# A change to a kernel

A Trainium2 kernel in Tile. Each change is traced through the code before it is run; then its result is given, and at the end why.

## The reference

~~~python
import math
import jax, jax.numpy as jnp
from jax import lax
import numpy as np
D_MODEL = 1024
BATCH = 1
SEQ = 256
DEPTH = 2
CHUNK = 64
N_META = 16
SSM_WIDTH = D_MODEL // 2
SSM_GROUP = 16
N_SSM_GROUPS = SSM_WIDTH // SSM_GROUP
SSM_STATE = 64
HEAD_DIM = 64
ATTN_HEADS = (D_MODEL // 2) // HEAD_DIM
ATTN_WIDTH = ATTN_HEADS * HEAD_DIM
Q_BLOCK = 128
D_FF = 2816
N_BRANCH = 2
RMS_EPS = 1e-6
DT_MIN, DT_MAX = 1e-3, 1e-1
IN_WIDTH = SSM_WIDTH + 3 * ATTN_WIDTH + ATTN_HEADS + N_BRANCH * D_MODEL
kernel_name = "hybrid_s5_fox_macaron_meta"
def rmsnorm(x, g):
    xf = x.astype(jnp.float32)
    y = xf * lax.rsqrt(jnp.mean(xf * xf, axis=-1, keepdims=True) + RMS_EPS)
    return (y * g.astype(jnp.float32)).astype(x.dtype)
def swiglu(h, w_gate, w_up, w_down):
    return (jax.nn.silu(h @ w_gate) * (h @ w_up)) @ w_down
def _complex_combine(left, right):
    a1r, a1i, b1r, b1i = left
    a2r, a2i, b2r, b2i = right
    return (a2r * a1r - a2i * a1i,
            a2r * a1i + a2i * a1r,
            a2r * b1r - a2i * b1i + b2r,
            a2r * b1i + a2i * b1r + b2i)
def s5_mixer(u, a_re, a_im, log_dt, b_re, b_im, c_re, c_im, d_skip, w_glu):
    f32 = jnp.float32
    bsz, L, _ = u.shape
    ug = u.astype(f32).reshape(bsz, L, N_SSM_GROUPS, SSM_GROUP)
    dt = jnp.exp(log_dt.astype(f32))[:, None]
    lam_re = a_re.astype(f32)
    lam_im = a_im.astype(f32)
    mag = jnp.exp(lam_re * dt)
    ab_re = mag * jnp.cos(lam_im * dt)
    ab_im = mag * jnp.sin(lam_im * dt)
    den = lam_re * lam_re + lam_im * lam_im
    n_re = ab_re - 1.0
    coef_re = (n_re * lam_re + ab_im * lam_im) / den
    coef_im = (ab_im * lam_re - n_re * lam_im) / den
    bu_re = jnp.einsum('blgc,gpc->blgp', ug, b_re.astype(f32))
    bu_im = jnp.einsum('blgc,gpc->blgp', ug, b_im.astype(f32))
    bb_re = coef_re * bu_re - coef_im * bu_im
    bb_im = coef_re * bu_im + coef_im * bu_re
    a_r = jnp.broadcast_to(ab_re, bb_re.shape)
    a_i = jnp.broadcast_to(ab_im, bb_im.shape)
    _, _, h_re, h_im = lax.associative_scan(_complex_combine, (a_r, a_i, bb_re, bb_im), axis=1)
    y = (jnp.einsum('blgp,gcp->blgc', h_re, c_re.astype(f32))
         - jnp.einsum('blgp,gcp->blgc', h_im, c_im.astype(f32))
         + d_skip.astype(f32).reshape(N_SSM_GROUPS, SSM_GROUP) * ug)
    y = jax.nn.gelu(y.reshape(bsz, L, SSM_WIDTH)).astype(u.dtype)
    z = y @ w_glu
    return z[..., :SSM_WIDTH] * jax.nn.sigmoid(z[..., SSM_WIDTH:])
def forgetting_attention(q, k, v, f_logit):
    L = q.shape[1]
    log_f = jax.nn.log_sigmoid(f_logit.astype(jnp.float32))
    cum = jnp.cumsum(log_f, axis=1).transpose(0, 2, 1)
    scale = HEAD_DIM ** -0.5
    outs = []
    for start in range(0, L, Q_BLOCK):
        end = min(start + Q_BLOCK, L)
        qb = q[:, start:end]
        kb = k[:, :end]
        vb = v[:, :end]
        s = jnp.einsum('bqhd,bkhd->bhqk', qb, kb).astype(jnp.float32) * scale
        s = s + cum[:, :, start:end, None] - cum[:, :, None, :end]
        causal = jnp.arange(end)[None, :] <= jnp.arange(start, end)[:, None]
        s = jnp.where(causal, s, -jnp.inf)
        p = jax.nn.softmax(s, axis=-1)
        outs.append(jnp.einsum('bhqk,bkhd->bqhd', p.astype(v.dtype), vb))
    return jnp.concatenate(outs, axis=1)
def setup_inputs(seed: int = 0) -> dict:
    key = jax.random.key(seed)
    ks = iter(jax.random.split(key, 40))
    f32 = jnp.float32
    def nrm(shape, scale):
        return jax.random.normal(next(ks), shape, f32) * scale
    def gain(shape):
        return 1.0 + nrm(shape, 0.02)
    G, P, C = N_SSM_GROUPS, SSM_STATE, SSM_GROUP
    x = jax.random.normal(next(ks), (BATCH, SEQ, D_MODEL), f32)
    meta = nrm((N_META, D_MODEL), 1.0)
    g_ffn1 = gain((DEPTH, D_MODEL))
    w1_gate = nrm((DEPTH, D_MODEL, D_FF), D_MODEL ** -0.5)
    w1_up = nrm((DEPTH, D_MODEL, D_FF), D_MODEL ** -0.5)
    w1_down = nrm((DEPTH, D_FF, D_MODEL), D_FF ** -0.5)
    g_mix = gain((DEPTH, D_MODEL))
    w_in = nrm((DEPTH, D_MODEL, IN_WIDTH), D_MODEL ** -0.5)
    b_gate = nrm((DEPTH, N_BRANCH * D_MODEL), 0.02)
    b_f = 2.0 + nrm((DEPTH, ATTN_HEADS), 0.5)
    n_idx = jnp.arange(P, dtype=f32)
    ssm_a_re = -0.5 + nrm((DEPTH, G, P), 0.01)
    ssm_a_im = math.pi * n_idx + nrm((DEPTH, G, P), 0.01)
    ssm_log_dt = jax.random.uniform(next(ks), (DEPTH, G), f32,
                                    minval=math.log(DT_MIN), maxval=math.log(DT_MAX))
    ssm_b_re = nrm((DEPTH, G, P, C), (2.0 * C) ** -0.5)
    ssm_b_im = nrm((DEPTH, G, P, C), (2.0 * C) ** -0.5)
    ssm_c_re = nrm((DEPTH, G, C, P), (2.0 * P) ** -0.5 * 4.0)
    ssm_c_im = nrm((DEPTH, G, C, P), (2.0 * P) ** -0.5 * 4.0)
    ssm_d = nrm((DEPTH, SSM_WIDTH), 1.0)
    w_glu = nrm((DEPTH, SSM_WIDTH, 2 * SSM_WIDTH), SSM_WIDTH ** -0.5)
    w_br_a = nrm((DEPTH, SSM_WIDTH, D_MODEL), SSM_WIDTH ** -0.5)
    w_br_b = nrm((DEPTH, ATTN_WIDTH, D_MODEL), ATTN_WIDTH ** -0.5)
    w_o = nrm((DEPTH, D_MODEL, D_MODEL), D_MODEL ** -0.5)
    g_ffn2 = gain((DEPTH, D_MODEL))
    w2_gate = nrm((DEPTH, D_MODEL, D_FF), D_MODEL ** -0.5)
    w2_up = nrm((DEPTH, D_MODEL, D_FF), D_MODEL ** -0.5)
    w2_down = nrm((DEPTH, D_FF, D_MODEL), D_FF ** -0.5)
    g_final = gain((D_MODEL,))
    return {"x": x, "meta": meta,
            "g_ffn1": g_ffn1, "w1_gate": w1_gate, "w1_up": w1_up, "w1_down": w1_down,
            "g_mix": g_mix, "w_in": w_in, "b_gate": b_gate, "b_f": b_f,
            "ssm_a_re": ssm_a_re, "ssm_a_im": ssm_a_im, "ssm_log_dt": ssm_log_dt,
            "ssm_b_re": ssm_b_re, "ssm_b_im": ssm_b_im, "ssm_c_re": ssm_c_re, "ssm_c_im": ssm_c_im,
            "ssm_d": ssm_d, "w_glu": w_glu, "w_br_a": w_br_a, "w_br_b": w_br_b, "w_o": w_o,
            "g_ffn2": g_ffn2, "w2_gate": w2_gate, "w2_up": w2_up, "w2_down": w2_down,
            "g_final": g_final}
def reference(x, meta, g_ffn1, w1_gate, w1_up, w1_down, g_mix, w_in, b_gate, b_f,
              ssm_a_re, ssm_a_im, ssm_log_dt, ssm_b_re, ssm_b_im, ssm_c_re, ssm_c_im,
              ssm_d, w_glu, w_br_a, w_br_b, w_o, g_ffn2, w2_gate, w2_up, w2_down, g_final):
    bsz = x.shape[0]
    h = jnp.concatenate([jnp.broadcast_to(meta[None].astype(x.dtype), (bsz, N_META, D_MODEL)), x], axis=1)
    L = h.shape[1]
    o_u = 0
    o_q = o_u + SSM_WIDTH
    o_k = o_q + ATTN_WIDTH
    o_v = o_k + ATTN_WIDTH
    o_f = o_v + ATTN_WIDTH
    o_g = o_f + ATTN_HEADS
    for l in range(DEPTH):
        h = h + 0.5 * swiglu(rmsnorm(h, g_ffn1[l]), w1_gate[l], w1_up[l], w1_down[l])
        n = rmsnorm(h, g_mix[l])
        z = n @ w_in[l]
        u = z[..., o_u:o_q]
        q = z[..., o_q:o_k].reshape(bsz, L, ATTN_HEADS, HEAD_DIM)
        k = z[..., o_k:o_v].reshape(bsz, L, ATTN_HEADS, HEAD_DIM)
        v = z[..., o_v:o_f].reshape(bsz, L, ATTN_HEADS, HEAD_DIM)
        f_logit = z[..., o_f:o_g] + b_f[l]
        gates = jax.nn.sigmoid(z[..., o_g:] + b_gate[l])
        y_a = s5_mixer(u, ssm_a_re[l], ssm_a_im[l], ssm_log_dt[l], ssm_b_re[l], ssm_b_im[l],
                       ssm_c_re[l], ssm_c_im[l], ssm_d[l], w_glu[l])
        y_b = forgetting_attention(q, k, v, f_logit).reshape(bsz, L, ATTN_WIDTH)
        merged = gates[..., :D_MODEL] * (y_a @ w_br_a[l]) + gates[..., D_MODEL:] * (y_b @ w_br_b[l])
        h = h + merged @ w_o[l]
        h = h + 0.5 * swiglu(rmsnorm(h, g_ffn2[l]), w2_gate[l], w2_up[l], w2_down[l])
    return rmsnorm(h[:, N_META:], g_final)
_drawn_inputs = setup_inputs
def setup_inputs(seed=0):
    import zlib
    import numpy as np
    out = dict(_drawn_inputs(seed))
    spreads = {}
    factors = {'g_ffn1': 4.446,
     'g_mix': 5.09,
     'b_gate': 8.0,
     'ssm_a_re': 8.0,
     'g_ffn2': 5.161,
     'g_final': 2.793}
    for name, (base, spread) in spreads.items():
        noise = np.random.default_rng([zlib.crc32(name.encode()), seed]).standard_normal(out[name].shape)
        drawn = base * np.exp(spread * noise) if base else spread * noise
        out[name] = __import__('jax').numpy.asarray(drawn.astype(out[name].dtype))
    for name, factor in factors.items():
        out[name] = (out[name] * factor).astype(out[name].dtype)
    return out
~~~

## The kernel

This version passes the check below. Parts that the changes do not touch are left out, as marked.

~~~python
import numpy as np
import concourse.bacc as bacc
import concourse.bass as bass
import concourse.tile as tile
from concourse import bass_utils, mybir
F32 = mybir.dt.float32
F32R = mybir.dt.float32r
I32 = mybir.dt.int32
AF = mybir.ActivationFunctionType
ALU = mybir.AluOpType
AX = mybir.AxisListType
PSUM = bass.MemoryType.PSUM
P = 128
D = 1024
KD = D // P
SEQ = 256
NMETA = 16
T = SEQ + NMETA
DFF = 2816
NF = DFF // P
DEPTH = 2
HEADS = 8
HD = 64
NJ = 16
TS = T // 2
EPS = 1e-6
LEAD = 4
RAW = 4
SMALL = 200
FFN_BUDGET = 900.0
QKV_BUDGET = 1600.0
GATE_BUDGET = 3000.0
LATE_BUDGET = 2600.0
EARLY_B = 0
LATE_GATES = 16
MID = 6
WARM = 10
START = 8
BLOCK = 1024
MASKED = -float(2.0 ** 100)
O_U, O_Q, O_K, O_V, O_F, O_G = 0, 512, 1024, 1536, 2048, 2056
MAGIC = 12582912.0
TOKB = ((0, NMETA), (NMETA, P), (NMETA + P, P))
PCOL = {}
def _pcols():
    n = 0
    for name, w in (("g1", KD), ("gm", KD), ("g2", KD), ("bg", 16), ("bf", 1), ("d", 4)):
        for l in range(DEPTH):
            PCOL[name, l] = n
            n += w
    PCOL["gf", 0] = n
    n += KD
    for name in ("are", "aim", "ldt"):
        PCOL[name, 0] = n
        n += DEPTH * NJ
    return n
NPAR = _pcols()
C_L, C_R, C_SEL = 0, 3, 6
R_ID, R_MASK, R_MASK0 = 0, P, 2 * P
NCONST, NCONSTR = 14, 2 * P + NMETA
def layer_units():
    ffn = [KD * P] * (2 * NF) + [8 * P, 8 * P, 6 * P] * KD
    mix = [KD * P] * 4 + [KD * 32] + [KD * P] * 28 + [KD * P] * (4 + 4 + 4 + 8)
    return ffn + mix + ffn
def plan():
    units = layer_units() * DEPTH
    blocks, where, off = [], [], 0
    for i, w in enumerate(units):
        if i > 4 and blocks and blocks[-1][1] + w <= BLOCK:
            blocks[-1][1] += w
        else:
            blocks.append([off, w])
        where.append((len(blocks) - 1, blocks[-1][1] - w, w))
        off += w
    return blocks, where, off
BLOCKS, WHERE, NCOL = plan()
class Slots:
    def __init__(self, pool, tag, n, shape):
        self.pool, self.tag, self.shape = pool, tag, shape
        self.free, self.held, self.count = list(range(n)), {}, 0
    def take(self, dt=F32):
        i = self.free.pop(0)
        self.count += 1
        t = self.pool.tile(self.shape, dt, tag=f"{self.tag}{i}", name=f"{self.tag}{i}_{self.count}", bufs=1)
        self.held[id(t)] = (i, t)
        return t
    def give(self, *tiles):
        for t in tiles:
            self.free.append(self.held.pop(id(t))[0])
class Tiles:
    def __init__(self, slots, n, dt=F32):
        self.slots = slots
        self.t = [slots.take(dt) for _ in range((n + 3) // 4)]
    def __call__(self, i, n=1):
        t = self.t[i // 4]
        return t[:, i % 4] if n == 1 else t[:, i % 4 : i % 4 + n]
    def give(self):
        self.slots.give(*self.t)
class Weights:
    def __init__(self, nc, pool, dram):
        self.nc, self.pool, self.dram = nc, pool, dram
        self.raw, self.part = {}, {}
        self.nb = self.nh = self.nl = self.nu = 0
    def load(self):
        if self.nb >= len(BLOCKS):
            return
        off, w = BLOCKS[self.nb]
        t = self.pool.tile([P, BLOCK], F32, tag="raw", name=f"raw{self.nb}", bufs=RAW)
        src = self.dram[off * P : (off + w) * P].rearrange("(p n) -> p n", p=P)
        self.nc.sync.dma_start(t[:, :w], src)
        self.raw[self.nb] = t
        self.nb += 1
    def high(self, parts=1):
        i, nc = self.nh, self.nc
        if i >= len(WHERE):
            return
        b, c, w = WHERE[i]
        while self.nb <= min(b + RAW - 1, len(BLOCKS) - 1):
            self.load()
        r = self.raw[b][:, c : c + w]
        hi = self.pool.tile([P, D], F32R, tag="wh", name=f"wh{i}", bufs=LEAD + 1)
        for c in range(0, w, w // parts):
            nc.scalar.copy(hi[:, c : c + w // parts], r[:, c : c + w // parts])
        self.part[i] = (hi, r)
        self.nh += 1
    def low(self, parts=1):
        i, nc = self.nl, self.nc
        if i >= len(WHERE):
            return
        w = WHERE[i][2]
        hi, r = self.part[i]
        lo = self.pool.tile([P, D], F32R, tag="wl", name=f"wl{i}", bufs=LEAD)
        for c in range(0, w, w // parts):
            k = slice(c, c + w // parts)
            nc.vector.tensor_sub(lo[:, k], r[:, k], hi[:, k].bitcast(F32))
        self.part[i] = (hi, lo)
        self.nl += 1
    def take(self):
        hi, lo = self.part.pop(self.nu)
        self.nu += 1
        return hi, lo
def body(tc, nc, ins, out):
    v, s, pe = nc.vector, nc.scalar, nc.tensor
    with (
        tc.tile_pool(name="const", bufs=1) as cp,
        tc.tile_pool(name="w", bufs=1) as wp,
        tc.tile_pool(name="m4", bufs=1) as mp,
        tc.tile_pool(name="tmp", bufs=1) as tp,
        tc.tile_pool(name="ps", bufs=1, space=PSUM) as pp,
        tc.tile_pool(name="b2", bufs=1, space=PSUM) as bp,
        tc.manual_schedule(),
    ):
        names = iter(range(10**6))
        halves = Slots(mp, "m", 17, [P, 4, T])
        banks = Slots(pp, "ps", 6, [P, 512])
        temps = Slots(tp, "t", 6, [P, T])
        bank, tmp = banks.take, temps.take
        def big(n, dt=F32):
            return Tiles(halves, n, dt)
        def buf(tag, bufs, shape, dt=F32):
            return tp.tile(shape, dt, tag=tag, name=f"{tag}{next(names)}", bufs=bufs)
        W = Weights(nc, wp, ins["wts"])
        h = cp.tile([P, KD, T], F32, name="h")
        par = cp.tile([P, NPAR], F32, name="par")
        con = cp.tile([P, NCONST], F32, name="con")
        nc.scalar.dma_start(par, ins["par"])
        for d in range(0, KD, 2):
            nc.sync.dma_start(h[:, d : d + 2], ins["hT"][:, d : d + 2])
            if d in (0, 4):
                W.load()
        nc.gpsimd.dma_start(con, ins["con"])
        rcon = cp.tile([P, NCONSTR], F32R, name="rcon")
        identr, ident = rcon[:, R_ID : R_ID + P], rcon[:, R_ID : R_ID + P].bitcast(F32)
        ones = cp.tile([P, P], F32, name="ones")
        v.memset(ones, 1.0)
        eps = cp.tile([P, 1], F32, name="eps")
        v.memset(eps, EPS)
        s.activation(buf("nbf", 2, [P, 1]), eps, AF.Copy, scale=eps)
        acc = cp.tile([P, T], F32, name="acc")
        rstd = cp.tile([P, T], F32, name="rstd")
        def pc(name, l, i=0, n=1):
            c = PCOL[name, l] + i
            return par[:, c : c + n]
        state = {"tick": 0, "bg": None, "credit": 0.0, "budget": FFN_BUDGET}
        queue, tails, mids = [], [], []
        tail = tails.append
        def later(n, fn):
            queue.append((state["tick"] + n, fn))
        def due(limit):
            while True:
                for i, (t, fn) in enumerate(queue):
                    if t <= limit:
                        queue.pop(i)
                        fn()
                        break
                else:
                    return
        def background(all_of_it=False):
            g = state["bg"]
            state["credit"] = min(state["credit"], 0.0) + state["budget"]
            while g is not None and (all_of_it or state["credit"] > 0):
                c = next(g, None)
                if c is None:
                    state["bg"] = g = None
                elif c < 0:
                    return
                else:
                    state["credit"] -= c
        def tick():
            state["tick"] += 1
            pump = not state.pop("pumped", False)
            if pump:
                W.high()
            due(state["tick"])
            if pump:
                W.low()
            background()
            while tails:
                tails.pop(0)()
        def flush():
            due(10**9)
            while tails:
                tails.pop(0)()
        def finish_background():
            while state["bg"] is not None or mids:
                background(True)
                for fn in [mids.pop(0) for _ in range(len(mids))]:
                    fn()
                due(state["tick"] + 1)
        def unit(ps, hi, lo, c0, ks, xh, xl, k0, t0, first=True, last=True, l0=0, width=P):
            n = T - t0
            ks = range(ks) if isinstance(ks, int) else ks
            for i in ks:
                if len(mids) and i == MID:
                    for fn in [mids.pop(0) for _ in range(len(mids))]:
                        fn()
                a, b = (w[:, c0 + i * width : c0 + (i + 1) * width] for w in (hi, lo))
                mh, ml = xh(k0 + i)[:, t0:], xl(l0 + k0 + i)[:, t0:]
                pe.matmul(ps[:width, :n], lhsT=a, rhs=mh, start=first and i == ks[0], stop=False)
                pe.matmul(ps[:width, :n], lhsT=a, rhs=ml, start=False, stop=False)
                pe.matmul(ps[:width, :n], lhsT=b, rhs=mh, start=False, stop=last and i == ks[-1])
        def group(specs, early, kts, xh, xl, t0, l0=0):
            for i, (ps, hi, lo, c0) in enumerate(specs):
                unit(ps, hi, lo, c0, early, xh, xl, 0, t0, True, False, l0)
                if i == 0:
                    W.high()
                    W.low()
                    state["pumped"] = True
            for ps, hi, lo, c0 in specs:
                unit(ps, hi, lo, c0, range(early, kts), xh, xl, 0, t0, False, True, l0)
        def split(hi, lo, x, then=None, when=None):
            s.copy(hi, x)
            def low():
                v.tensor_sub(lo, x, hi.bitcast(F32))
                if then is not None:
                    then()
            if when is None:
                later(1, low)
            else:
                when(low)
        def norm_in(d, gname, l, hh, hl, t0):
            x, g = h[:, d, t0:], pc(gname, l, d)
            a, b = hh(d)[:, t0:], hl(d)[:, t0:]
            s.activation(a, x, AF.Copy, scale=g)
            def low():
                v.scalar_tensor_tensor(b, x, g, a.bitcast(F32), ALU.mult, ALU.subtract)
            later(1, low)
        def square(d, t0):
            q = acc if d == 0 else tmp()
            s.activation(q[:, t0:], h[:, d, t0:], AF.Square)
            def add():
                v.tensor_add(acc[:, t0:], acc[:, t0:], q[:, t0:])
                temps.give(q)
            if d:
                later(1, add)
        def norm_scale(t0):
            ps = bank()
            pe.matmul(ps[:, : T - t0], lhsT=ones, rhs=acc[:, t0:], start=True, stop=True)
            def root():
                r = tmp()
                s.activation(r[:, t0:], ps[:, : T - t0], AF.Sqrt, bias=eps, scale=1.0 / D)
                v.reciprocal(rstd[:, t0:], r[:, t0:])
                temps.give(r)
                banks.give(ps)
            later(1, root)
        def ffn(hh, hl, t0, finish, opening=None, closing=None):
            n = T - t0
            ah, al = big(NF, F32R), big(NF, F32R)
            for f in range(NF):
                pg, pu = bank(), bank()
                if f == 0:
                    early = KD - 1 if opening is None else KD - 2
                    group([(pg, *W.take(), 0), (pu, *W.take(), 0)], early, KD, hh, hl, t0)
                    if opening is None:
                        norm_scale(t0)
                    else:
                        opening()
                    tick()
                else:
                    unit(pg, *W.take(), 0, KD, hh, hl, 0, t0)
                    tick()
# ... lines 302 to 304 left out
                def e1(pg=pg, pu=pu, f=f):
# ... lines 306 to 310 left out
                    def e2():
                        v.tensor_mul(y[:, :n], y[:, :n], pu[:, :n])
                        banks.give(pu)
                        s.copy(ah(f)[:, t0:], y[:, :n])
                        def e3():
                            v.tensor_sub(al(f)[:, t0:], y[:, :n], ah(f)[:, t0:].bitcast(F32))
                            temps.give(y)
                        later(1, e3)
                    later(1, e2)
                later(4 if f == 0 and opening is not None else 1, e1)
                tick()
            hh.give()
# ... lines 323 to 332 left out
                def e(ps=ps, d=d):
                    t = tmp()
                    v.tensor_mul(t[:, t0:], ps[:, :n], rstd[:, t0:])
                    banks.give(ps)
                    v.scalar_tensor_tensor(h[:, d, t0:], t[:, t0:], 0.5, h[:, d, t0:], ALU.mult, ALU.add)
                    temps.give(t)
                    finish(d)
# ... lines 340 to 344 left out
        ssm = {n: cp.tile([P, N2], F32, name=f"ssm_{n}") for n in ("mag", "er", "ei", "kr", "ki")}
        def small(name):
            return tp.tile([P, N2], F32, tag=f"s_{name}", name=f"s_{name}{next(names)}", bufs=1)
        def exp_small(dst, x, a, n, r):
# ... lines 349 to 363 left out
            i = tp.tile([P, N2], I32, tag="s_i", name=f"s_i{next(names)}", bufs=1)
# ... lines 365 to 441 left out
        E = cp.tile([P, 2, NJ, TS + 1], F32, name="E")
        Bh = cp.tile([P, 2, 4, P], F32R, name="Bh")
        Bl = cp.tile([P, 2, 4, P], F32R, name="Bl")
        Cx = cp.tile([P, 4, NJ, 32], F32, name="Cx")
        Dh = cp.tile([P, 4, P], F32R, name="Dh")
        Dl = cp.tile([P, 4, P], F32R, name="Dl")
        def ssm_tables(l):
# ... lines 449 to 493 left out
            while n <= TS:
                m = min(n, TS + 1 - n)
                step = 4 if m > 48 else NJ
                for j in range(0, NJ, step):
                    jj = slice(j, j + step)
# ... lines 499 to 544 left out
        def ssm_branch(l, uh, ul, yr, t0, ready):
            n = T - t0
            def bu(j):
                pb = bp.tile([P, 2, 512], F32, tag="b2", name=f"bu{next(names)}")
                m, q = divmod(j, 4)
                rows = slice(32 * q, 32 * q + 32)
                for r in range(2):
                    a, b, x, y = Bh[rows, r, m, :], Bl[rows, r, m, :], uh(m)[rows], ul(m)[rows]
                    pe.matmul(pb[:, r, :T], lhsT=a, rhs=x, start=True, stop=False)
                    pe.matmul(pb[:, r, :T], lhsT=a, rhs=y, start=False, stop=False)
                    pe.matmul(pb[:, r, :T], lhsT=b, rhs=x, start=False, stop=True)
                return pb
# ... lines 557 to 572 left out
            def turn(dst, x, j):
                d = dst.rearrange("p (k r) t -> p k r t", k=2)
                for a, tab in ((0, E[:, :, j, 1:][:, :, ::-1]), (TS, E[:, :, j, :TS])):
                    v.tensor_tensor(
                        d[:, :, :, a : a + TS], x[:, :, a : a + TS].unsqueeze(1).to_broadcast([P, 2, 2, TS]),
                        tab.unsqueeze(2).to_broadcast([P, 2, 2, TS]), ALU.mult,
                    )
                    yield 635
            pbs = {}
            def ask(j):
                mids.append(lambda: pbs.__setitem__(j, bu(j)))
            def shut(m, qt):
                def finish():
                    if not banks.free:
                        mids.append(finish)
                        return
                    ps = out_m(m, qt)
                    halves.give(*qt)
                    def store():
                        s.copy(yr(m)[:, t0:], ps[:, :n])
                        stored.append(m)
                        banks.give(ps)
                    later(1, store)
# ... lines 596 to 633 left out
        met = cp.tile([P, NMETA], F32, name="met")
        fmet = cp.tile([P, P], F32, name="fmet")
        def mixer(l, hh, hl, t0, finish):
# ... lines 637 to 640 left out
            def scaled(ps, dst, lo, by=None):
                if by is None:
                    v.tensor_mul(dst[:, lo:], ps[:, : T - lo], rstd[:, lo:])
                else:
                    v.scalar_tensor_tensor(dst[:, lo:], ps[:, : T - lo], by, rstd[:, lo:], ALU.mult, ALU.mult)
                banks.give(ps)
            ready = set()
            def have_u(ps, m):
                u = tmp()
                scaled(ps, u, 0)
                def done():
                    temps.give(u)
                    ready.add(m)
                split(uh(m), ul(m), u, done)
            state["bg"] = ssm_branch(l, uh, ul, yr, t0, ready)
            state["budget"] = QKV_BUDGET
            for m in range(4):
                if m == 0:
                    first = [bank(), bank()]
                    group([(p, *W.take(), 0) for p in first], KD - 1, KD, hh, hl, 0)
                    norm_scale(0)
                ps = first[m] if m < 2 else bank()
                if m >= 2:
                    unit(ps, *W.take(), 0, KD, hh, hl, 0, 0)
                tick()
                later(1 if m else 2, lambda ps=ps, m=m: have_u(ps, m))
            psf = bank()
            unit(psf, *W.take(), 0, KD, hh, hl, 0, 0, width=32)
# ... lines 669 to 695 left out
                        def forget4():
                            for dst, z, k in ((cum_l, w, C_L), (cum_r, e, C_R)):
                                v.scalar_tensor_tensor(dst[:32], c, con[:32, k + 2 : k + 3], z, ALU.mult, ALU.add)
                            temps.give(*held, hi)
# ... lines 700 to 706 left out
            def turned(pt=pt):
                for b, (_, w) in enumerate(TOKB):
                    s.copy(rT[:w, b : b + 1], pt[:w, b * P : b * P + 1])
                banks.give(pt)
# ... lines 711 to 719 left out
                    def e2():
                        pt = bank()
                        for b, (o, w) in enumerate(TOKB):
                            pe.transpose(pt[:w, b * P : (b + 1) * P], t[:, o : o + w], ident)
                        def e3():
                            for b, (o, w) in enumerate(TOKB):
                                s.activation(
                                    vn[:w, b, m * P : (m + 1) * P], pt[:w, b * P : (b + 1) * P], AF.Copy,
                                    scale=rT[:w, b : b + 1],
                                )
                            banks.give(pt)
                        later(1, e3)
                    later(1, e2)
                later(1, e1)
            for m in range(8):
                ps = bank()
                lo = 0 if m < 4 else t0
                unit(ps, *W.take(), 0, KD, hh, hl, 0, lo)
                tick()
                dst = ks(m) if m < 4 else qs(m - 4)
                later(1, lambda ps=ps, dst=dst, lo=lo, by=None if m < 4 else 0.125: scaled(ps, dst, lo, by))
            heads, biases = {}, {}
            def scores_met():
                z = tmp()
                zz = z[:, :P].rearrange("p (m q) -> p m q", m=4)
                v.memset(z[:, :P], 0.0)
                for r0 in range(2):
                    rows = slice(r0 * HD, r0 * HD + HD)
                    v.tensor_copy(zz[rows, :, r0 * NMETA : (r0 + 1) * NMETA], qs(0, 4)[rows, :, :NMETA])
                x = tmp(F32R)
                v.tensor_tensor(
                    x[:32, :P].rearrange("p (h q) -> p h q", h=HEADS),
                    cum_l[:32, :NMETA].bitcast(F32).unsqueeze(1).to_broadcast([32, HEADS, NMETA]),
                    con[:32, C_SEL : C_SEL + HEADS].unsqueeze(2).to_broadcast([32, HEADS, NMETA]), ALU.mult,
                )
                def products():
                    ps = bank()
                    pe.matmul(ps[:, :NMETA], lhsT=x[:32, :P], rhs=cum_r[:32, :NMETA], start=True, stop=False)
                    pe.matmul(ps[:, :NMETA], lhsT=identr, rhs=rcon[:, R_MASK0 : R_MASK0 + NMETA], start=False, stop=False)
                    for m in range(4):
                        pe.matmul(
                            ps[32 * m : 32 * m + 32, :NMETA], lhsT=zz[:, m], rhs=ks(m)[:, :NMETA], start=False, stop=True
                        )
                    temps.give(x, z)
                    def soft():
                        mx, rs = buf("mx", 2, [P, 4]), buf("rs", 2, [P, 4])
                        v.reduce_max(mx[:, :1], ps[:, :NMETA], axis=AX.X, negate=True)
                        s.activation(met, ps[:, :NMETA], AF.Exp, bias=mx[:, :1], accum_out=rs[:, :1])
                        banks.give(ps)
                        def soft2():
                            v.reciprocal(rs[:, 1:2], rs[:, :1])
                            s.activation(met, met, AF.Copy, scale=rs[:, 1:2])
                            def flip():
                                pa = bank()
                                pe.transpose(pa[:NMETA, :P], met, ident)
                                def e():
                                    s.copy(fmet[:NMETA], pa[:NMETA, :P])
                                    banks.give(pa)
                                later(1, e)
                            mids.append(flip)
                        later(1, soft2)
                    later(1, soft)
                mids.append(products)
            def bias(hd):
                b = tmp(F32R)
                s.activation(b[:32], cum_r[:32].bitcast(F32), AF.Copy, scale=con[:32, C_SEL + hd : C_SEL + hd + 1])
                biases[hd] = b
            def scores(hd):
                m, r0 = divmod(hd, 2)
                rows = slice(r0 * HD, r0 * HD + HD)
                ps = bank()
                pt = buf("P", 3, [P, 2 * T - P])
                cols = {1: (T, NMETA + P), 2: (0, T)}
                sel = biases.pop(hd)
                for b in (1, 2):
                    o, w = TOKB[b]
                    c, nk = cols[b]
                    qc = slice(o, o + P)
                    dst = ps[:, c : c + nk]
                    pe.matmul(dst, lhsT=qs(m)[rows, qc], rhs=ks(m)[rows, :nk], start=True, stop=False)
                    dd = ps[:, c + o : c + nk]
                    pe.matmul(dd, lhsT=identr, rhs=rcon[:, R_MASK : R_MASK + P], start=False, stop=False)
                    pe.matmul(dst, lhsT=cum_l[:32, qc], rhs=sel[:32, :nk], start=False, stop=True)
                temps.give(sel)
                def soft():
                    mx, rs = buf("mx", 2, [P, 4]), buf("rs", 2, [P, 4])
                    for b in (1, 2):
                        c, nk = cols[b]
                        v.reduce_max(mx[:, b : b + 1], ps[:, c : c + nk], axis=AX.X, negate=True)
                    some = slice(1, 3)
                    for b in (1, 2):
                        c, nk = cols[b]
                        s.activation(
                            pt[:, c : c + nk], ps[:, c : c + nk], AF.Exp,
                            bias=mx[:, b : b + 1], accum_out=rs[:, b : b + 1],
                        )
                    banks.give(ps)
                    def soft2():
                        rc = buf("rc", 2, [P, 4])
                        v.reciprocal(rc[:, some], rs[:, some])
                        for b in (1, 2):
                            c, nk = cols[b]
                            s.activation(pt[:, c : c + nk], pt[:, c : c + nk], AF.Copy, scale=rc[:, b : b + 1])
                    later(1, soft2)
                later(1, soft)
                heads[hd] = (pt, cols)
            def flip(hd):
                pt, cols = heads[hd]
                pa, pb = bank(), bank()
                for b in (1, 2):
                    o, w = TOKB[b]
                    c = cols[b][0]
                    pe.transpose(pa[:NMETA, o : o + w], pt[:w, c : c + NMETA], ident[:w, :w])
                pe.transpose(pb[:, 0:P], pt[:, T + NMETA : T + NMETA + P], ident)
                pe.transpose(pb[:, P : 2 * P], pt[:, NMETA : NMETA + P], ident)
                pe.transpose(pb[:, 2 * P : 3 * P], pt[:, NMETA + P : T], ident)
                def e():
                    fa = buf("fa", 2, [P, T])
                    fb = buf("fb", 2, [P, 3 * P])
                    s.copy(fa[:NMETA, NMETA:], pa[:NMETA, NMETA:T])
                    s.copy(fb, pb[:, : 3 * P])
                    banks.give(pa, pb)
                    heads[hd] = (fa, fb)
                later(1, e)
            def values(m):
                ps = bank()
                pair = []
                for r0 in range(2):
                    hd = 2 * m + r0
                    pair.append((slice(r0 * HD, r0 * HD + HD), slice(hd * HD, hd * HD + HD), *heads.pop(hd)))
                if t0 == 0:
                    for r0 in range(2):
                        rows, cc = pair[r0][:2]
                        q = fmet[:NMETA, (2 * m + r0) * NMETA : (2 * m + r0 + 1) * NMETA]
                        pe.matmul(ps[rows, :NMETA], lhsT=vn[:NMETA, 0, cc], rhs=q, start=True, stop=True)
                for rows, cc, fa, fb in pair:
                    pe.matmul(ps[rows, NMETA:T], lhsT=vn[:NMETA, 0, cc], rhs=fa[:NMETA, NMETA:], start=True, stop=False)
                for rows, cc, fa, fb in pair:
                    pe.matmul(ps[rows, NMETA + P : T], lhsT=vn[:, 2, cc], rhs=fb[:, 2 * P :], start=False, stop=False)
                for rows, cc, fa, fb in pair:
                    pe.matmul(ps[rows, NMETA:T], lhsT=vn[:, 1, cc], rhs=fb[:, : 2 * P], start=False, stop=True)
                def e():
                    split(yb(m)[:, t0:], yb(4 + m)[:, t0:], ps[:, t0:T], lambda: banks.give(ps), tail)
                later(1, e)
            def gelus():
                for m in stored:
                    y = yr(m)[:, t0:]
                    s.activation(y, y, AF.Gelu_apprx_tanh)
                    split(ya(m)[:, t0:], ya(4 + m)[:, t0:], y)
                stored.clear()
            bias(0)
            yb = big(8, F32R)
            gB, gA = big(8), None
            for i in range(16):
                state["budget"] = GATE_BUDGET if i < 11 else LATE_BUDGET
                if i == 8:
                    qs.give()
                    ks.give()
                    gA = big(8)
                g, m = (gB, i) if i < 8 else (gA, i - 8)
                ps = bank()
                unit(ps, *W.take(), 0, KD, hh, hl, 0, t0)
                tick()
                def e(ps=ps, dst=g(m)[:, t0:], late=i >= 16 - LATE_GATES):
                    if late:
                        s.copy(dst, ps[:, :n])
                    else:
                        v.tensor_mul(dst, ps[:, :n], rstd[:, t0:])
                    banks.give(ps)
                later(1, e)
                if 5 <= i < 12 and i % 2 == 1:
                    values((i - 5) // 2)
                if 3 <= i < 11:
                    flip(i - 3)
                if i < 8:
                    scores(i)
                    if i == 0 and t0 == 0:
                        scores_met()
                if i < 7:
                    bias(i + 1)
            hh.give()
            hl.give()
            flush()
            gate_todo = [(gB, 8, m) for m in range(8)] + [(gA, 0, m) for m in range(8)]
            def gates(k):
                for g, o, m in gate_todo[:k]:
                    if (m if o else 8 + m) >= 16 - LATE_GATES:
                        v.tensor_mul(g(m)[:, t0:], g(m)[:, t0:], rstd[:, t0:])
                    s.activation(g(m)[:, t0:], g(m)[:, t0:], AF.Sigmoid, bias=pc("bg", l, o + m))
                del gate_todo[:k]
            def branch_b(i):
                hi, lo = W.take()
                for k in range(2):
                    ps = bank()
                    unit(ps, hi, lo, k * 512, 4, yb, yb, 0, t0, l0=4)
                    def e(ps=ps, d=2 * i + k):
                        v.tensor_mul(gB(d)[:, t0:], ps[:, :n], gB(d)[:, t0:])
                        banks.give(ps)
                    later(2, e)
                gates(1)
                tick()
            ya = big(8, F32R)
            gelus()
            for i in range(EARLY_B):
                branch_b(i)
            finish_background()
            state["budget"] = FFN_BUDGET
            flush()
            gelus()
            flush()
            for x in (uh, ul, yr):
                x.give()
            zg = big(8, F32R)
            for m in range(4):
                if m == 0:
                    specs = []
                    for _ in range(2):
                        hi, lo = W.take()
                        specs += [(bank(), hi, lo, 0), (bank(), hi, lo, 512)]
                    group(specs, 3, 4, ya, ya, t0, 4)
                elif m > 1:
                    hi, lo = W.take()
                    specs = [(bank(), hi, lo, 0), (bank(), hi, lo, 512)]
                    for x in specs:
                        unit(*x, 4, ya, ya, 0, t0, l0=4)
                p2, p1 = (x[0] for x in specs[2 * (m == 1) :][:2])
                def e(p1=p1, p2=p2, m=m):
                    t = tmp()
                    s.activation(t[:, :n], p2[:, :n], AF.Sigmoid)
                    def e2():
                        v.tensor_mul(t[:, :n], t[:, :n], p1[:, :n])
                        banks.give(p1, p2)
                        split(zg(m)[:, t0:], zg(4 + m)[:, t0:], t[:, :n], lambda: temps.give(t))
                    later(1, e2)
                tick()
                later(1, e)
                gates(3)
            flush()
            ya.give()
            mh, ml = big(8, F32R), big(8, F32R)
            for i in range(4):
                if i + EARLY_B < 4:
                    branch_b(i + EARLY_B)
                hi, lo = W.take()
                specs = [(bank(), hi, lo, 0), (bank(), hi, lo, 512)]
                if i == 0:
                    group(specs, 3, 4, zg, zg, t0, 4)
                else:
                    for x in specs:
                        unit(*x, 4, zg, zg, 0, t0, l0=4)
                for k in range(2):
                    def e(ps=specs[k][0], d=2 * i + k):
                        t = tmp()
                        v.tensor_mul(t[:, :n], ps[:, :n], gA(d)[:, t0:])
                        banks.give(ps)
                        v.tensor_add(t[:, :n], t[:, :n], gB(d)[:, t0:])
                        split(mh(d)[:, t0:], ml(d)[:, t0:], t[:, :n], lambda: temps.give(t))
                    later(2, e)
                gates(1)
                tick()
            flush()
            yb.give()
            zg.give()
            gA.give()
            gB.give()
            first = [bank(), bank()]
            group([(p, *W.take(), 0) for p in first], 6, KD, mh, ml, t0)
            for d in range(8):
                ps = first[d] if d < 2 else bank()
                if d >= 2:
                    unit(ps, *W.take(), 0, KD, mh, ml, 0, t0)
                def e(ps=ps, d=d):
                    v.tensor_add(h[:, d, t0:], ps[:, :n], h[:, d, t0:])
                    banks.give(ps)
                    finish(d)
                tick()
                later(1, e)
            mh.give()
            ml.give()
            flush()
        warm = bank()
        for i in range(WARM):
            pe.matmul(warm[:, :P], lhsT=ones, rhs=ones, start=i == 0, stop=i == WARM - 1)
        banks.give(warm)
        hh, hl = big(KD, F32R), big(KD, F32R)
        for d in range(KD):
            norm_in(d, "g1", 0, hh, hl, 0)
            state["tick"] += 1
            due(state["tick"])
            if d == 1:
                W.high(2)
                W.low(2)
            elif d == 5:
                W.high(2)
                W.low(2)
        flush()
        W.high()
        W.high()
        W.low()
        def constants():
            slot = halves.take()
            raw = slot.rearrange("p a t -> p (a t)")[:, :NCONSTR]
            nc.gpsimd.dma_start(raw, ins["conr"])
            def rounded():
                s.copy(rcon, raw)
                halves.give(slot)
            later(2, rounded)
        def setup_then_tables():
            yield from ssm_setup()
            yield from ssm_tables(0)
        def squares():
            for d in range(KD):
                later(d // 3, lambda d=d: square(d, 0))
            due(state["tick"])
            later(START, constants)
            later(START, lambda: state.update(bg=setup_then_tables()))
        rows, ms, rms = [], [], buf("rms", 1, [P, 4])
        def prepare():
            both = bp.tile([P, 2, 512], F32, tag="b2", name="rows0")
            rows.append((both[:, 0], both[:, 1]))
            rows.append((bank(), bank()))
            s.activation(rms[:, 2:3], eps, AF.Sqrt)
        def final(d):
            t0 = NMETA
            x, q, g = tmp(), acc if d == 0 else tmp(), pc("gf", 0, d)
            s.activation(q[:, t0:], h[:, d, t0:], AF.Square)
            if d < KD - 1:
                s.activation(x[:, t0:], h[:, d, t0:], AF.Copy, scale=g)
            else:
                v.tensor_scalar(x[:, t0:], h[:, d, t0:], g, None, ALU.mult)
            def turn():
                if 0 < d < KD - 1:
                    v.tensor_add(acc[:, t0:], acc[:, t0:], q[:, t0:])
                if d == KD - 2:
                    ms.extend((bank(), bank()))
                if d >= KD - 2:
                    y = q if d == KD - 1 else acc
                    for b in range(2):
                        pe.matmul(
                            ms[b][:, :1], lhsT=y[:, TOKB[b + 1][0] : TOKB[b + 1][0] + P], rhs=ones[:, :1],
                            start=d == KD - 2, stop=d == KD - 1,
                        )
                for b in range(2):
                    o = TOKB[b + 1][0]
                    pe.transpose(rows[b][d // 4][:, d % 4 * P : d % 4 * P + P], x[:, o : o + P], ident)
                if d:
                    temps.give(q)
                temps.give(x)
            later(1, turn)
        for l in range(DEPTH):
            last = l == DEPTH - 1
            t0 = NMETA if last else 0
            nh = []
            def fin(gname, ll, lo):
                def f(d):
                    if not nh:
                        nh.extend((big(KD, F32R), big(KD, F32R)))
                    norm_in(d, gname, ll, nh[0], nh[1], lo)
                    square(d, lo)
                return f
            ffn(hh, hl, 0, fin("gm", l, 0), squares if l == 0 else None)
            finish_background()
            hh, hl = nh
            nh = []
            mixer(l, hh, hl, t0, fin("g2", l, t0))
            hh, hl = nh
            nh = []
            if not last:
                state["bg"] = ssm_tables(l + 1)
                ffn(hh, hl, t0, fin("g1", l + 1, 0))
                hh, hl = nh
            else:
                ffn(hh, hl, t0, final, None, prepare)
        for b in range(2):
            s.activation(rms[:, b : b + 1], ms[b][:, :1], AF.Sqrt, bias=eps, scale=1.0 / D)
        v.reciprocal(rms[:, :2], rms[:, :2])
        o = [halves.take().rearrange("p a t -> p (a t)")[:, : 2 * 512].rearrange("p (b c) -> p b c", b=2) for _ in range(2)]
        for b in range(2):
            v.tensor_scalar(o[0][:, b], rows[b][0], rms[:, b : b + 1], None, ALU.mult)
            s.activation(o[1][:, b], rows[b][1], AF.Copy, scale=rms[:, b : b + 1])
            nc.sync.dma_start(out[b * P : (b + 1) * P, :512], o[0][:, b])
        nc.scalar.dma_start(out[:, 512:].rearrange("(b p) c -> p b c", b=2), o[1])
def _tiles(w):
    k, c = w.shape
    return w.reshape(k // P, P, c // P, P).transpose(2, 1, 0, 3)
def _stream(inp):
    out = np.empty(NCOL * P, np.float32)
    units = []
    def put(a):
        units.append(np.ascontiguousarray(a).reshape(P, -1))
    def ffn(wg, wu, wd):
        g, u, d = _tiles(wg), _tiles(wu), _tiles(wd)
        for f in range(NF):
            put(g[f])
            put(u[f])
        for i in range(KD):
            for a, b in ((0, 8), (8, 16), (16, 22)):
                put(d[i][:, a:b])
    def pair(w, c):
        t = _tiles(w)
        for a, b in c:
            put(np.concatenate([t[a], t[b]], axis=1))
    for l in range(DEPTH):
        ffn(inp["w1_gate"][l], inp["w1_up"][l], inp["w1_down"][l])
        w = inp["w_in"][l]
        for a in _tiles(w[:, O_U : O_U + 512]):
            put(a)
        put(np.tile(w[:, O_F : O_F + HEADS], (1, 32 // HEADS)).reshape(KD, P, 32).transpose(1, 0, 2))
        for o in (O_V, O_K, O_Q, O_G + D, O_G + D + 512, O_G, O_G + 512):
            for a in _tiles(w[:, o : o + 512]):
                put(a)
        for i in range(EARLY_B):
            pair(inp["w_br_b"][l], [(2 * i, 2 * i + 1)])
        pair(inp["w_glu"][l], [(4 + i, i) for i in range(4)])
        for i in range(4):
            if i + EARLY_B < 4:
                pair(inp["w_br_b"][l], [(2 * (i + EARLY_B), 2 * (i + EARLY_B) + 1)])
            pair(inp["w_br_a"][l], [(2 * i, 2 * i + 1)])
        for a in _tiles(inp["w_o"][l]):
            put(a)
        ffn(inp["w2_gate"][l], inp["w2_up"][l], inp["w2_down"][l])
    assert [u.shape[1] for u in units] == layer_units() * DEPTH
    i = 0
    for off, w in BLOCKS:
        c, blk = 0, out[off * P : (off + w) * P].reshape(P, w)
        while c < w:
            blk[:, c : c + units[i].shape[1]] = units[i]
            c += units[i].shape[1]
            i += 1
    return out
def _params(inp):
    par = np.zeros((P, NPAR), np.float32)
    def put(name, l, a):
        par[:, PCOL[name, l] : PCOL[name, l] + a.shape[1]] = a
    for l in range(DEPTH):
        for name, key in (("g1", "g_ffn1"), ("gm", "g_mix"), ("g2", "g_ffn2"), ("bg", "b_gate"), ("d", "ssm_d")):
            put(name, l, inp[key][l].reshape(-1, P).T)
        put("bf", l, np.tile(inp["b_f"][l], P // HEADS)[:, None])
    put("gf", 0, inp["g_final"].reshape(-1, P).T)
    put("are", 0, inp["ssm_a_re"].reshape(DEPTH * NJ, P).T)
    put("aim", 0, inp["ssm_a_im"].reshape(DEPTH * NJ, P).T)
    put("ldt", 0, np.repeat(inp["ssm_log_dt"][:, :, None], 64, axis=2).reshape(DEPTH * NJ, P).T)
    return par
def _consts():
    c, r = np.zeros((P, NCONST), np.float32), np.zeros((P, NCONSTR), np.float32)
    i = np.arange(P)
    r[:, R_ID : R_ID + P] = np.eye(P)
    r[:, R_MASK : R_MASK + P] = np.where(i[None, :] <= i[:, None], 0.0, MASKED)
# ... lines 1168 to 1178 left out
def _ssm_mats(inp):
    B = np.zeros((DEPTH, P, 2, 4, P), np.float32)
    C = np.zeros((DEPTH, P, 2, NJ, 32), np.float32)
    for r, (kb, kc) in enumerate((("ssm_b_re", "ssm_c_re"), ("ssm_b_im", "ssm_c_im"))):
        for gi in range(2):
            b = inp[kb].reshape(DEPTH, 4, 4, 2, 64, 16)[:, :, :, gi]
            for q in range(4):
                rows = slice(q * 32 + gi * 16, q * 32 + gi * 16 + 16)
                B[:, rows, r, :, gi * 64 : gi * 64 + 64] = b[:, :, q].transpose(0, 3, 1, 2)
            c = inp[kc].reshape(DEPTH, NJ, 2, 16, 64)[:, :, gi]
            C[:, gi * 64 : gi * 64 + 64, r, :, gi * 16 : gi * 16 + 16] = c.transpose(0, 3, 1, 2)
    return B, C
def kernel(**inputs):
    inp = {k: np.asarray(a) for k, a in inputs.items()}
    B, C = _ssm_mats(inp)
# ... lines 1194 to 1204 left out
    ins = {
        k: nc.dram_tensor(k, a.shape, mybir.dt.from_np(a.dtype), kind="ExternalInput").ap()
        for k, a in arrays.items()
    }
    out = nc.dram_tensor("out", (SEQ, D), F32, kind="ExternalOutput").ap()
# ... lines 1210 to 1217 left out
~~~

## The check

Each version is built for the chip and then run in the instruction-level simulator with its race detector on. The run must end, and the outputs must be finite and agree with the reference within bounds. A version can fail by a data race, a semaphore race, a deadlock, NaN or inf, wrong values, a read of memory that it has not written, or a refusal by the build. The simulator fills memory that was never written with NaN and refuses most reads of bytes that still belong to an earlier tile. Tile gives a tile its slot at its first write; tiles of one tag take their slots in the order in which the code first writes them, while other ready work may be reordered; a deadlock over slots is found when the kernel is built.

## Change 1, to the kernel above

~~~diff
--- before.py
+++ after.py
@@ -29,9 +29,9 @@
 SMALL = 200
 FFN_BUDGET = 900.0
 QKV_BUDGET = 1600.0
-GATE_BUDGET = 3000.0
+GATE_BUDGET = 2700.0
 LATE_BUDGET = 2600.0
-EARLY_B = 0
+EARLY_B = 2
 LATE_GATES = 16
 MID = 6
 WARM = 10
@@ -974,7 +974,7 @@
                         banks.give(ps)
                         v.tensor_add(t[:, :n], t[:, :n], gB(d)[:, t0:])
                         split(mh(d)[:, t0:], ml(d)[:, t0:], t[:, :n], lambda: temps.give(t))
-                    later(2, e)
+                    later(1, e)
                 gates(1)
                 tick()
             flush()
~~~

### Trace

1. Hunks in order.
 - `GATE_BUDGET` 3000.0 to 2700.0: less background SSM work per `tick()` for i < 11 of the gate loop. No shape or tag changes.
 - `EARLY_B` 0 to 2: `branch_b(0)` and `branch_b(1)` run between the first `gelus()` and `finish_background()`. They touch `yb`, `gB`, PSUM banks, weight units and `gate_todo`. `_stream` reads the same constant.
 - `later(2, e)` to `later(1, e)` in the merge loop: the epilogue reading `gA(d)`, `gB(d)` and writing `mh`/`ml` runs one tick sooner.

2. Does the weight stream still match? The host puts pairs (0,1) and (2,3) of `w_br_b`, then four `w_glu` pairs, then for i = 0, 1 the pair (4,5) or (6,7) before each `w_br_a` pair, then `w_br_a` alone for i = 2, 3. The kernel takes early 0, 1, then glu, then `branch_b(2)`, a0, `branch_b(3)`, a1, a2, a3. The orders agree. Every unit here is `KD * P` wide, so `layer_units()` is unchanged. Each `branch_b` takes one unit and its tick pumps one; the lead holds.

3. Is `yb` complete before `branch_b(0)`? The last `values` call is at i = 11, and its split goes through `later(1, e)` and `tail`. The `flush()` after `hl.give()` runs `due(10**9)` and then all tails, so both `yb(m)` and `yb(4 + m)` have been written in code order. This closes.

4. Do six banks suffice? `flush()` has run the pending stores. `branch_b(0)` holds 2, `branch_b(1)` brings that to 4, and its tick releases the first two. `unit` runs `mids` only at `i == MID` = 6, and these units run i = 0..3, so no deferred function takes a bank inside them. `finish` in `shut` also tests `if not banks.free`. The lines of `ssm_branch` and `out_m` that are left out are not guessed at; the printed demand fits.

5. Is each `gB(d)` a sigmoid when `branch_b`'s epilogue multiplies it? Call the tick at entry N.
 - `branch_b(0)`: queues e for d = 0, 1 at N+2. `gates(1)` handles `gate_todo[0]`, that is `gB(0)`. `tick()` makes N+1; nothing of these is due.
 - `branch_b(1)`: queues e for d = 2, 3 at N+3. `gates(1)` handles `gB(1)`. `tick()` makes N+2, and e for d = 0, 1 runs: `v.tensor_mul(gB(d)[:, t0:], ps[:, :n], gB(d)[:, t0:])` reads finished sigmoids. These two columns are right.
 - The loop ends with only `gB(0)` and `gB(1)` gated.

6. When does e for d = 2, 3 run? If background or mids remain, `finish_background()` calls `due(state["tick"] + 1)`, which is N+3, so it fires there. Otherwise the following `flush()` fires it. Between the loop and that point there is no `gates` call; the next is `gates(3)` at the end of glu trip m = 0. So the multiply is certain to read `gB(2)` and `gB(3)` while they hold the raw logits copied by `s.copy(dst, ps[:, :n])` (`LATE_GATES` = 16 makes every gate late).

7. What follows? `gates(3)` at m = 0 takes todo entries 2, 3, 4. For `gB(2)` it multiplies by `rstd` and applies `AF.Sigmoid` with the bias, over the product. The result is sigmoid(z · branch · rstd + b) where the reference wants sigmoid(z · rstd + b) · branch. Tile keeps these accesses in the order traced, so this is no race: the program itself has the wrong order. The values are finite, in 0..1. The merge adds them for d = 2, 3, which is 256 of the 1024 merged features, in both layers, and `w_o` spreads that over all of `h`.

8. The rest of the gates: early 2 plus glu 12 makes 14; in the merge loop trip 0, `branch_b(2)` adds one and the trip itself the last. `gB(4)`..`gB(7)` are gated in the glu loop, before the e of `branch_b(2)` and `branch_b(3)`. These are right.

9. Is `later(1, e)` in the merge safe? In trip 0, `branch_b(2)` queues d = 4, 5 two ticks out and ticks once; the merge e for d = 0, 1 is then due on the next tick, and `due` pops in insertion order. The e for d = 0, 1 reads `gB(0)`, `gB(1)`, already multiplied, and `gA(0)`, `gA(1)`, gated in the glu loop. Trips 2 and 3 read `gB(4)`..`gB(7)`, multiplied in trips 0 and 1. Two temps per trip, returned after a later tick, stay within six. This closes.

10. The smaller `GATE_BUDGET` leaves more for `finish_background()`, which drains until the generator ends; the second `gelus()` takes the remaining `stored` entries. No printed line ties a value to the budget.

11. Weighing: no printed slot, bank or order fault stops the build or the run. The multiply of `gB(2)` and `gB(3)` before their sigmoid happens on every schedule and leaves finite but badly wrong merged features. The forecast is wrong values.

Verdict before the run: it gives wrong values (chance of passing: 3 in 100).

### Result

The version gave wrong values.

~~~text
output 0 (1, 256, 1024): relative error 3.813e-01 (under 2e-2 is asked for); farthest at (0, 215, 504): 0.5992345809936523 for 6.461771011352539
~~~

## Trying a fix

Steps 5 to 7 found this fault. The error 3.813e-01, against 2e-2, fits `gB(2)` and `gB(3)` being multiplied by their branch before their sigmoid. Each `branch_b` multiplies two columns but calls `gates(1)`. A repair must gate both columns before that multiply is traced.

~~~diff
--- before.py
+++ after.py
@@ -917,5 +917,5 @@
                         banks.give(ps)
                     later(2, e)
-                gates(1)
+                gates(2)
                 tick()
             ya = big(8, F32R)
~~~

The two early calls now gate `gB(0)` to `gB(3)`, each pair before its multiply can run. The four `gates(3)` calls gate the other twelve, so all sixteen are done before the merge, where `gates` finds an empty list. No bank, temp, half slot or weight unit is added. The build and run already ended with these allocations, so the remaining risk is a numeric fault hidden by the first, perhaps in left-out SSM lines. Chance of passing: 95 in 100.

The patched version passed the check.

The run confirms that the order of `gates` against the multiplies was the whole failure; the patched version was not run on a chip. The patch cures the fault and keeps every hunk of the change, though no run tested `GATE_BUDGET` or `later(1, e)` alone. It gives up only the spread of gates into the merge trips, where `gates(1)` now finds an empty list. A `gates(4)` ahead of the early loop would mend it too.

## Why change 1 failed

A value prepared in place must be prepared, in the order traced, before its deferred consumer. Tile keeps the traced order of conflicting accesses to one tile, so it preserves a wrong order as faithfully as a right one.

In the original kernel the same `gates(1)` was protected by `EARLY_B = 0`: four `gates(3)` calls gated 12 entries, all of `gB` included, before any `branch_b`. The code orders the operations wrongly, so a chip would compute the same wrong values (not run).

The trace in hindsight. The forecast was right. Steps 5 and 6 decided it, and they hold. Step 4 left `ssm_branch` and `out_m` open for the bank demand; both runs reached the output comparison, so banks did not stop them. Steps 9 and 10 cleared `later(1, e)` and `GATE_BUDGET`; both stay in the patched version, which passed, and that supports them.

To carry over. When a stage is moved earlier in a software-pipelined kernel, count the in-place preparations done per trip against the items each trip consumes, and check that each preparation precedes its deferred consumer in program order.
